# A change to a kernel

A Trainium2 kernel in Tile. Each change is traced through the code before it is run; then its result is given, and at the end why.

## The inputs

From the reference program:

~~~python
D_MODEL = 1024
BATCH = 1
SEQ = 1024
DEPTH = 2
PLE_DIM = 256
D_FF = 4 * D_MODEL
N_EVEN = (DEPTH + 1) // 2
N_ODD = DEPTH // 2
EPS = 1e-6
DIFF_DH = 64
DIFF_HEADS = D_MODEL // 256
DIFF_WIDTH = DIFF_HEADS * 2 * DIFF_DH
SWA_DH = 64
SWA_WIDTH = D_MODEL - DIFF_WIDTH
SWA_HEADS = SWA_WIDTH // SWA_DH
DILATED_CONFIGS = ((128, 1), (512, 4), (2048, 16))
Q_BLOCK = 128
SSM_GROUP_CH = 16
SSM_STATE = 64
SSM_WIDTH = D_MODEL // 2
SSM_GROUPS = SSM_WIDTH // SSM_GROUP_CH
CONV_WIDTH = D_MODEL - SSM_WIDTH
CONV_K = 3
EVEN_IN = 3 * DIFF_WIDTH + 3 * SWA_WIDTH
ODD_IN = SSM_WIDTH + 3 * CONV_WIDTH
kernel_name = 'hybrid_diffattn_dilated_s5_shortconv_trunk'
~~~

The reference program's inputs, by name, type and shape:

~~~text
x: float32 [1, 1024, 1024]
p: float32 [2, 1, 1024, 256]
norm_mix: float32 [2, 1024]
norm_mlp: float32 [2, 1024]
norm_ple: float32 [2, 1024]
w_mlp_in: float32 [2, 1024, 4096]
w_mlp_out: float32 [2, 4096, 1024]
w_ple_proj: float32 [2, 256, 1024]
w_ple_gate: float32 [2, 1024, 1024]
attn_w_in: float32 [1, 1024, 3072]
attn_w_out: float32 [1, 1024, 1024]
diff_lq1: float32 [1, 64]
diff_lk1: float32 [1, 64]
diff_lq2: float32 [1, 64]
diff_lk2: float32 [1, 64]
diff_sub_gain: float32 [1, 128]
rc_w_in: float32 [1, 1024, 2048]
rc_w_out: float32 [1, 1024, 1024]
ssm_lambda_re: float32 [1, 32, 64]
ssm_lambda_im: float32 [1, 32, 64]
ssm_log_dt: float32 [1, 32]
ssm_b_re: float32 [1, 32, 64, 16]
ssm_b_im: float32 [1, 32, 64, 16]
ssm_c_re: float32 [1, 32, 16, 64]
ssm_c_im: float32 [1, 32, 16, 64]
ssm_d: float32 [1, 32, 16]
ssm_w_glu: float32 [1, 512, 512]
conv_w: float32 [1, 3, 512]
norm_final: float32 [1024]
~~~

## The kernel

This version passes the check below. Parts that the changes do not touch are left out, as marked.

~~~python
import math
import concourse.bass as bass
import concourse.tile as tile
from concourse import mybir
from contextlib import ExitStack
F32 = mybir.dt.float32
F32R = mybir.dt.float32r
BF16 = mybir.dt.bfloat16
I32 = mybir.dt.int32
AF = mybir.ActivationFunctionType
ALU = mybir.AluOpType
PSUM = bass.MemoryType.PSUM
DRAM = bass.MemoryType.DRAM
LEFT, RIGHT = "left", "right"
P = 128
T = 1024
H = 512
D = 1024
KB = D // P
FB = 32
EPS = 1e-6
NEG = -1e30
class Weave:
# ... lines 24 to 27 left out
    def add(self, lane, wait, f):
        self.lanes.setdefault(lane, []).append((self.now + wait, f))
    def fill_one(self):
        c = next(self.fill, None)
        if c is None:
# ... lines 33 to 36 left out
    def drain(self, until):
        while not until():
            heads = sorted((l[0][0], n) for n, l in self.lanes.items() if l)
            due = heads and heads[0][0] <= self.now
            if (not due or self.filled < self.main) and self.fill_one():
                continue
            lane = heads[0][1]
            _, f = self.lanes[lane].pop(0)
# ... lines 45 to 51 left out
class Trunk:
    def __init__(self, tc, A):
        self.tc, self.nc, self.A = tc, tc.nc, A
        self.mx = None
        self.n_maps = 6
        self.post = self.chained = lambda *chain: None
        self.new = False
    def hi(self, out, in_, scale=1.0):
        self.nc.scalar.activation(out, in_, AF.Copy, scale=scale)
    def lo(self, out, full, hi):
        self.nc.vector.tensor_tensor(out, full, hi.bitcast(F32), ALU.subtract)
    def wtile(self, src, keep=None):
        raw = self.wp.tile([P, 1024], F32, tag="wr", bufs=2, name="wr")
        self.nc.sync.dma_start(raw, src)
        pool, n = (keep, KB - 3) if keep else (self.wp, 3)
        h = pool.tile([P, 1024], F32R, tag="wh", bufs=n, name="wh")
        l = pool.tile([P, 1024], F32R, tag="wl", bufs=n, name="wl")
        self.hi(h, raw)
        self.post(("a", 1024))
        self.weng.tensor_tensor(l, raw, h.bitcast(F32), ALU.subtract)
        return h, l
    def mm3(self, ps, L, R, first, last):
        mm = self.nc.tensor.matmul
        mm(ps, L[0], R[0], start=first, stop=False)
        mm(ps, L[0], R[1], start=False, stop=False)
        mm(ps, L[1], R[0], start=False, stop=last)
    def bank(self, w=H):
        pool = self.mp
        if self.mx is not None:
            pool = self.mp if self.bn % 8 < 2 else self.mx
            self.bn += 1
        t = pool.tile([P, 512], F32, tag="mm", name="mm")
        return t[:, :w]
    def rstd_split(self, acc, pool, width, tags, tags2=("z", "z", 4), bank=None):
        nc = self.nc
        ah = pool.tile([P, width], F32R, tag=tags[0], bufs=tags[2], name="rs_a")
        al = pool.tile([P, width], F32R, tag=tags[1], bufs=tags[2], name="rs_b")
        self.hi(ah, acc)
        self.lo(al, acc, ah)
        def sums(ps):
            nc.tensor.matmul(ps, self.ones, ah, start=True, stop=False)
            nc.tensor.matmul(ps, self.ones, al, start=False, stop=True)
        return self.rstd_of(sums, pool, width, tags2, bank or self.bank)
    def rstd_sum(self, accs, pool, width, tags, bank=None):
        def sums(ps):
            for a in accs:
                self.nc.tensor.matmul(ps, self.ones.bitcast(F32), a, start=a is accs[0], stop=a is accs[-1])
        return self.rstd_of(sums, pool, width, tags, bank or self.bank)
    def rstd_of(self, sums, pool, width, tags2, bank):
        nc = self.nc
        def fin(out, n_mean, eps, eng=nc.vector):
            ps = bank(width)
# ... lines 104 to 110 left out
            if eng is nc.vector:
# ... lines 112 to 118 left out
    def xsplit(self, h, g, xp):
        a = xp.tile([P, T], F32R, tag="xh", bufs=KB, name="xh")
        b = xp.tile([P, T], F32R, tag="xl", bufs=KB, name="xl")
        self.hi(a, h, scale=g)
        self.nc.vector.scalar_tensor_tensor(b, h, g, a.bitcast(F32), ALU.mult, ALU.subtract)
        return a, b
    def gain(self, i, k):
        return self.gains[:, i * KB + k : i * KB + k + 1]
    def run(self):
        tc, nc, A = self.tc, self.nc, self.A
        pool = tc.tile_pool
        with pool(name="w", bufs=1, side=LEFT) as self.wp, \
             pool(name="c", bufs=1, side=LEFT) as self.cp, \
             pool(name="dr", bufs=1, space=DRAM) as self.dp, \
             pool(name="mm0", bufs=2, space=PSUM) as self.mp, \
             tc.manual_schedule(engines={mybir.EngineType.PE}):
            self.log_exp()
            self.weng = nc.vector
            self.gains = self.cp.tile([P, 7 * KB], F32, name="gains")
            nc.sync.dma_start(self.gains, A["gains"])
            self.dram()
            nxt = ExitStack()
            xp = nxt.enter_context(pool(name="xs0", bufs=1, side=LEFT))
            for l in range(2):
                if l == 0:
                    self.attention(xp)
                with pool(name=f"md{l}", bufs=6, space=PSUM, reuse_waits="tile") as self.mx, ExitStack() as rs:
# ... lines 146 to 161 stand in the diff
                    if l == 0:
                        self.ple(l, xs, st, tp, xp)
                    else:
                        self.ple_last(xs, st, tp, xp)
                    self.mx = None
            nxt.close()
    def log_exp(self):
        self.tc.keep_in_program_order(self.nc.scalar.preload_act_table_set("natural_log_exp_and_others"))
    def consts(self):
        nc, A, cp = self.nc, self.A, self.cp
        self.ident = cp.tile([P, P], F32, name="ident")
        nc.sync.dma_start(self.ident, A["ident"])
        o = cp.tile([P, P], F32, name="o")
        nc.vector.memset(o, 1.0)
        self.ones = cp.tile([P, P], F32R, name="ones")
        self.hi(self.ones, o)
    def dram(self):
        dp = self.dp
        self.y_d = [[dp.tile([P, T], F32, name=f"y{k}{s}") for s in "hl"] for k in range(KB)]
# ... lines 181 to 186 stand in the diff
        ps = [self.bank() for _ in jobs]
        for k in kbs:
            for (w, xs, col, n), b in zip(jobs, ps):
                s = slice(n * H, n * H + H)
                wk = col(k)
                self.mm3(b, (wk[0], wk[1]), (xs[k][0][:, s], xs[k][1][:, s]), k == kbs[0], k == kbs[-1])
        return ps
    @staticmethod
    def cols(w):
        return lambda k: (w[0][:, k * P : k * P + P], w[1][:, k * P : k * P + P])
    def blocks(self, src, xs, count, kbs, out, lead=2, split=None, pre=()):
        m = 0
        while m < count:
            g = lead if m == 0 else 1
            ws = [pre[m + j] if m + j < len(pre) else self.wtile(src[m + j]) for j in range(g)]
            if m == 0 and split:
                jobs = [(w, self.cols(w), n, self.bank()) for w in ws for n in range(2)]
                for part in (kbs[:split], kbs[split:]):
                    for w, col, n, b in jobs:
                        s = slice(n * H, n * H + H)
                        for k in part:
                            self.mm3(b, col(k), (xs[k][0][:, s], xs[k][1][:, s]), k == kbs[0], k == kbs[-1])
                for j, (_, _, n, b) in enumerate(jobs):
                    out(j // 2, n, b)
                m += g
                continue
            jobs = [(w, xs, self.cols(w), n) for w in ws for n in range(2)]
# ... lines 214 to 216 left out
            else:
                for j, b in enumerate(self.chains(jobs, kbs)):
                    out(m + j // 2, j % 2, b)
            m += g
    def stats_new(self, acc, sq):
        return {"acc": None, "at": acc, "sq": sq}
    def stat_block(self, st, h):
        nc = self.nc
        if st["acc"] is None:
            st["acc"] = st["at"][0].tile([P, T], F32, tag=st["at"][1], bufs=st["at"][2], name="acc")
            nc.scalar.activation(st["acc"], h, AF.Square)
        else:
            sq = st["sq"][0].tile([P, T], F32, tag=st["sq"][1], bufs=st["sq"][2], name="sq")
            nc.scalar.activation(sq, h, AF.Square)
            nc.vector.tensor_tensor(st["acc"], st["acc"], sq, ALU.add)
    def rstd_full(self, st, rp, pool, n_z=4):
        r = rp.tile([P, T], F32, tag="rstd", bufs=1, name="rstd")
        hs = [slice(0, H), slice(H, T)]
        fs = [self.rstd_split(st["acc"][:, s], pool, H, ("z", "z", n_z), ("z", "z", n_z)) for s in hs]
        for f, s in zip(fs, hs):
            f(r[:, s], D, EPS)
        return r
    def y_load(self, xp, k):
        t = [xp.tile([P, T], F32R, tag=x, bufs=KB, name=x) for x in ("xh", "xl")]
# ... lines 241 to 243 left out
    def out_proj(self, l, xp, hp, xq, sp):
        nc, A = self.nc, self.A
        ws = []
        if l:
            ws = [self.wtile(A["w_out"][l * KB + j]) for j in range(3)]
            order = [4, 5, 6, 7, 0, 1, 2, 3]
        else:
            order = list(range(KB))
            self.ys = {}
        ys = self.ys
        for k in order:
            if k not in ys:
                self.y_load(xp, k)
        h, xs, st = {}, [], self.stats_new((sp, "acc", 1), (sp, "sq", 1) if l == 0 else (xp, "rstd", 1))
        def out(m, n, ps):
            if m not in h:
                h[m] = hp.tile([P, T], F32, tag="h", bufs=KB, name="h")
                nc.sync.dma_start(h[m], A["xT"][m] if l == 0 else self.h_d[m])
# ... lines 262 to 268 stand in the diff
    def mlp(self, l, h, xs, st, dp, hp, xq):
        nc, A = self.nc, self.A
        w1 = A["w_m1"][l * FB : (l + 1) * FB]
        nb = 5 if l == 0 else 6
        hid, nxs, nst, r = {}, [], self.stats_new((xq, "rstd", 1), (dp, "hl", nb)), []
        def up(fb, n, ps):
            if not r:
                if l:
                    self.log_exp()
                r.append(self.rstd_full(st, xq, dp))
                self.ss.close()
            s = slice(n * H, n * H + H)
            if fb not in hid:
                hid[fb] = [dp.tile([P, T], F32R, tag=x, bufs=nb, name=x) for x in ("hh", "hl")]
            z = dp.tile([P, H], F32, tag="z", bufs=4, name="z")
            nc.vector.tensor_tensor(z, ps, r[0][:, s], ALU.mult)
            nc.vector.scalar_tensor_tensor(z, z, 0.0, z, ALU.max, ALU.mult)
            self.hi(hid[fb][0][:, s], z)
            self.lo(hid[fb][1][:, s], z, hid[fb][0][:, s])
        def up_blocks(f0, f1, lead=1):
            self.blocks([w1[f] for f in range(f0, f1)], xs, f1 - f0, list(range(KB)), lambda m, n, ps: up(f0 + m, n, ps), lead)
        prep = self.s5_prep() if l == 0 else None
        up_blocks(0, 5, 2)
        for c in range(8):
            if prep:
                next(prep)
            for dp2 in range(4):
                w = self.wtile(A["w_m2"][(l * 8 + c) * 4 + dp2])
                for d in range(2):
                    m = 2 * dp2 + d
                    col = lambda k: tuple(w[j][:, (k - 4 * c) * 256 + d * P : (k - 4 * c) * 256 + d * P + P] for j in range(2))
                    for n in range(2):
                        s = slice(n * H, n * H + H)
                        ps = self.chains([(w, hid, col, n)], list(range(4 * c, 4 * c + 4)))[0]
                        nc.vector.tensor_tensor(h[m][:, s], ps, h[m][:, s], ALU.add)
                    if c == 7:
                        nc.sync.dma_start(self.h2_d[m], h[m])
                        nxs.append(self.xsplit(h[m], self.gain(3 * l + 2, m), xq))
                        self.stat_block(nst, h[m])
            for f in range(4 * c, 4 * c + 4):
                del hid[f]
            if c < 7:
                up_blocks(4 * c + 5, min(4 * c + 9, FB))
# ... lines 312 to 317 stand in the diff
        hn, nxs, st, ld, rs = {}, [], self.stats_new((xp, "rstd", 1), (tp, "sq", 1)), {}, []
        def out(m, n, ps):
            s = slice(n * H, n * H + H)
            if not rs:
                rs.append(self.rstd_full(st0, tp, tp))
            r = rs[0]
            if m not in ld:
                ld[m] = [tp.tile([P, T], F32, tag=x, bufs=n, name=x) for x, n in (("ho", 2), ("pp", 1))]
                nc.sync.dma_start(ld[m][0], self.h2_d[m])
                nc.sync.dma_start(ld[m][1], self.pp_d[l][m])
                hn[m] = tp.tile([P, T], F32, tag="hn", bufs=2, name="hn")
            z = tp.tile([P, H], F32, tag="z", bufs=4, name="z")
            nc.vector.tensor_tensor(z, ps, r[:, s], ALU.mult)
            nc.scalar.activation(z, z, AF.Sigmoid)
            nc.vector.tensor_tensor(z, z, ld[m][1][:, s], ALU.mult)
            ov = hn[m].rearrange("p (t c) -> p c t", t=8)[:, n * 64 : n * 64 + 64, :]
            v = lambda a: a.rearrange("p (c t) -> p c t", t=8)
            nc.vector.tensor_tensor(ov, v(z), v(ld[m][0][:, s]), ALU.add)
            if n:
                nc.sync.dma_start(self.h_d[m], hn[m])
                nxs.append(self.xsplit(hn[m], self.gain(3, m), xp))
                self.stat_block(st, hn[m])
        self.blocks(A["w_pg"][l * KB : (l + 1) * KB], xs, KB, list(range(KB)), out)
        self.st1, self.xs = st, nxs
    def ple_last(self, xs, st0, tp, wp):
        nc, A = self.nc, self.A
        ws, r, last, sq = {}, [], [], []
        he = tp.tile([P, KB * 256], F32, name="he", tag="he", bufs=1)
        def final(hn, acc, s, n):
# ... lines 347 to 350 left out
            else:
                self.log_exp()
# ... lines 353 to 360 left out
            for m in range(KB):
                nc.vector.scalar_tensor_tensor(hn[m], hn[m], self.gain(6, m), rf, ALU.mult, ALU.mult)
                nc.sync.dma_start(A["out"][m][:, s], hn[m])
        for t0, n in ((0, 512), (512, 256), (768, 256)):
            s = slice(t0, t0 + n)
            hn, acc = [], tp.tile([P, H], F32, tag="acc", bufs=2, name="acc")[:, :n]
            done, gate = {}, {}
            def products(m):
                if m not in ws:
                    ws[m] = self.wtile(A["w_pg"][KB + m], wp if m > 2 else None)
                done[m] = self.bank(n)
                for k in range(KB):
                    c = slice(k * P, k * P + P)
                    self.mm3(done[m], (ws[m][0][:, c], ws[m][1][:, c]), (xs[k][0][:, s], xs[k][1][:, s]), k == 0, k == KB - 1)
# ... lines 375 to 378 left out
            def add(m):
# ... lines 380 to 382 left out
                if m == 0:
                    nc.scalar.activation(acc, h, AF.Square)
                else:
                    sq.append(tp.tile([P, H], F32, tag="sq", bufs=3, name="sq")[:, :n])
                    nc.scalar.activation(sq[-1], h, AF.Square)
                    if t0 < 768 or m < KB - 3:
                        nc.vector.tensor_tensor(acc, acc, sq[-1], ALU.add)
                if t0 == 768 and m < 6:
                    nc.scalar.activation(h, h, AF.Copy, scale=self.gain(6, m))
                elif t0 == 768:
                    nc.gpsimd.tensor_scalar(h, h, self.gain(6, m), None, ALU.mult)
            pps = []
            for m in range(KB):
                pps.append(tp.tile([P, H], F32, tag="pp", bufs=3, name="pp")[:, :n])
                nc.sync.dma_start(pps[m], self.pp_d[1][m][:, s])
                if t0 < 768:
                    tag, w = ("hb", 256) if t0 else ("hn", H)
                    hn.append(tp.tile([P, w], F32, tag=tag, bufs=KB, name="hn")[:, :n])
                else:
                    hn.append(he[:, m * n : m * n + n])
                nc.sync.dma_start(hn[m], self.h2_d[m][:, s])
# ... lines 404 to 406 left out
                if not r:
                    r.append(self.rstd_full(st0, tp, tp))
                if m == 2 and last:
                    last.pop()()
# ... lines 411 to 414 left out
            last.append(lambda hn=hn, acc=acc, s=s, n=n: final(hn, acc, s, n))
        self.log_exp()
        last.pop()()
    def pexp(self, out, x, tmp):
        v = self.nc.vector
        n, f, p, i = tmp(), tmp(), tmp(), tmp(I32)
# ... lines 421 to 423 left out
        v.tensor_scalar(n, n, magic, None, ALU.subtract)
# ... lines 425 to 435 left out
    def sincos(self, so, co, x, tmp):
        v = self.nc.vector
        k, r, r2, s, c, q, e1, e2, e3 = [tmp() for _ in range(9)]
        magic = 12582912.0
        v.tensor_scalar(k, x, 0.6366197723675814, magic, ALU.mult, ALU.add)
        v.tensor_scalar(k, k, magic, None, ALU.subtract)
# ... lines 442 to 456 left out
        v.tensor_scalar(q, q, magic, None, ALU.subtract)
# ... lines 458 to 475 left out
    def s5_prep(self):
        nc, A, tc = self.nc, self.A, self.tc
        v = nc.vector
        G = 32
        with tc.tile_pool(name="prep", bufs=1, side=LEFT, reuse_waits="tile") as pr:
            cnt = [0]
            def keep(n, shape=(P, G), dt=F32):
                return pr.tile(list(shape), dt, name=n, tag=n, bufs=1)
            def tmp(dt=F32):
                return pr.tile([P, G], dt, name="tiny", tag="tiny", bufs=13)
# ... lines 486 to 493 left out
            self.pexp(dt, ld, tmp)
            x = tmp()
            v.tensor_tensor(x, lr, dt, ALU.mult)
            self.pexp(mag, x, tmp)
            x = tmp()
            v.tensor_tensor(x, li, dt, ALU.mult)
            self.sincos(sn, cs, x, tmp)
# ... lines 501 to 506 left out
            for n in (1, 2, 4):
# ... lines 508 to 514 left out
                v.tensor_tensor(dst[0], dst[0], v3(m), ALU.subtract)
# ... lines 516 to 519 left out
            for t in range(8):
                for j in range(2):
                    nc.scalar.copy(rv[j][:, t * G : (t + 1) * G], w(j, 7 - t))
            den, nr, cr, ci, y = tmp(), tmp(), keep("cr"), keep("ci"), tmp()
# ... lines 524 to 535 left out
            v.tensor_tensor(ci, ci, y, ALU.subtract)
# ... lines 537 to 542 left out
            for j in range(9):
                c2, s2, y = (tmp(), tmp(), tmp()) if j < 2 else (keep(f"rc{j}"), keep(f"rs{j}"), tmp())
# ... lines 545 to 547 left out
                v.tensor_tensor(c2, c2, y, ALU.subtract)
                v.scalar_tensor_tensor(s2, c, 2.0, s, ALU.mult, ALU.mult)
                rot.append((c2, s2))
# ... lines 551 to 568 left out
    def s5_quad(self, q, pr, pw, rv, cr, ci, rot, sgn, nsgn):
        nc, A = self.nc, self.A
# ... lines 571 to 575 left out
        raw = sm("bc")
# ... lines 577 to 590 left out
        def outer(out, tab, nt, X1, X2):
            m = big("om", nt * 64)
            sh = [P, 4, nt, 16]
# ... lines 594 to 606 left out
        ct, st = big("ct"), big("st")
        c3, s3 = [a.rearrange("p (g k) -> p g k", g=4) for a in (ct, st)]
        v.memset(c3[:, :, 0:1], 1.0)
        v.memset(s3[:, :, 0:1], 0.0)
        for j in range(7):
# ... lines 612 to 614 left out
            lo, hi = slice(0, n), slice(n, 2 * n)
# ... lines 616 to 646 left out
    def recurrent(self, xp):
        tc, nc, A = self.tc, self.nc, self.A
        with tc.tile_pool(name="rc", bufs=1, side=RIGHT, reuse_waits="tile") as self.ap:
# ... lines 650 to 668 left out
    def rc_run(self, xp):
        nc, A, ap = self.nc, self.A, self.ap
        v = nc.vector
        zt = lambda n="z": ap.tile([P, H], F32, name=n, tag="z", bufs=10)
# ... lines 673 to 683 left out
        def rt():
# ... lines 685 to 695 left out
        def uproj(sb, outer=False):
# ... lines 697 to 699 left out
            def mm(ps, t, k):
                c = slice((k % 4) * 256, (k % 4) * 256 + 256)
                s = slice(t * P, t * P + P)
                self.mm3(ps, (self.xs[k][0][:, s], self.xs[k][1][:, s]), (w[k // 4][0][:, c], w[k // 4][1][:, c]), k == 0, k == KB - 1)
            def out(ps, t):
                nc.scalar.activation(u4[:, :, t, :], ps.rearrange("p (g c) -> p g c", c=16), AF.Copy, scale=self.rT[:, t : t + 1])
# ... lines 706 to 780 left out
        for _ in uproj(0, True):
# ... lines 782 to 792 left out
        def quad(q):
# ... lines 794 to 808 left out
            def f_s():
# ... lines 810 to 815 left out
                S, t2 = zt("S"), zt("t2")
# ... lines 817 to 821 left out
                X = zt("X")
# ... lines 823 to 838 left out
            def f_y():
# ... lines 840 to 844 left out
                mm = nc.tensor.matmul
# ... lines 846 to 907 left out
        tc, nc, A = self.tc, self.nc, self.A
        with tc.tile_pool(name="at", bufs=1, side=RIGHT) as self.ap, \
# ... lines 910 to 916 left out
    def at_start(self, xp):
        nc, A, ap = self.nc, self.A, self.ap
        v = nc.vector
        w = {}
        self.xs = [[xp.tile([P, T], F32R, tag=t, bufs=KB, name=t) for t in ("xh", "xl")] for k in range(KB)]
        ps = {(x, n): (self.sp.tile([P, 512], F32, name="S", tag="S") if x == "k" else self.tp.tile([P, 512], F32, name="tp", tag="tp", bufs=2))
              for x in "kq" for n in range(2)}
        acc = [ap.tile([P, T], F32, name="acc", tag="p", bufs=self.n_maps) for _ in range(2)]
        both = [slice(0, H), slice(H, T)]
# ... lines 926 to 930 left out
        for k in range(KB):
            x = ap.tile([P, T], F32, name="x", tag=("k0", "k1", "p")[k % 3], bufs=(2, 2, self.n_maps)[k % 3])
            if k == 0:
                raw = self.wp.tile([P, 1024], F32, tag="wr", bufs=2, name="wr")
# ... lines 935 to 957 left out
        self.r0 = ap.tile([P, T], F32, name="rstd", tag="rstd", bufs=1)
# ... lines 959 to 962 left out
        banks = [lambda w: self.o_half(H), lambda w: self.sp.tile([P, 512], F32, name="S", tag="S")]
        rs = [self.rstd_sum([a[:, s] for a in acc], ap, H, ("z", "z", 4), b) for s, b in zip(both, banks)]
        for s, r in zip(both, rs):
            r(self.r0[:, s], D, EPS)
        for _ in range(8):
# ... lines 968 to 978 left out
    def ple_proj(self, l, m0, m1):
        nc, A, ap = self.nc, self.A, self.ap
        ps = []
        ms = range(m0, m1)
        w = {ms[0] // 4: self.wtile(A["w_pp"][2 * l + ms[0] // 4])}
        for k in range(2):
            raw = self.wp.tile([P, T], F32, tag="wr", bufs=2, name="praw")
# ... lines 986 to 1019 left out
        nc, A, cp = self.nc, self.A, self.cp
# ... lines 1021 to 1036 left out
    def qk_out(self, i, which, n, ps):
# ... lines 1038 to 1042 left out
        h = ap.tile([P, H], F32R, name="zh", tag="z", bufs=4)
        self.hi(h, z)
        l = ap.tile([P, H], F32R, name="zl", tag="z", bufs=4)
# ... lines 1046 to 1056 left out
        for j, (dst, a, b) in enumerate(out):
            c = j % 2
            me, ot = slice(64 * c, 64 * c + 64), slice(64 - 64 * c, 128 - 64 * c)
# ... lines 1060 to 1081 left out
        for tb in range(8):
# ... lines 1083 to 1098 left out
    def v_out(self, vc, tb, ps):
# ... lines 1100 to 1104 left out
        rt = self.rT0[:, tb : tb + 1]
# ... lines 1106 to 1109 left out
    def at_run(self, v0):
# ... lines 1111 to 1148 left out
        banks = {"S": [0.0] * 3, "tp": [0.0] * 2, "o": [0.0], "mm": [0.0] * 2}
        live, sdone = {}, {}
        def post(at, *chain):
            for e, n in chain:
                at = max(at + 0.13, free[e]) + (0.1 + n / 1200 if e == "a" else 0.07 + n / 960)
                free[e] = at
            return at
# ... lines 1156 to 1191 left out
            def f():
                cost = self.emit_s(u, live)
                t["maps"] += 1
                at = t["now"]
                for n in range(0, w, 512):
                    k = min(512, w - n)
                    at += 2 * k / 2400
                    e = post(at, ("d", k))
                    take("S", e)
                e = post(e, ("a", w))
                if i < 4 and c:
                    self.combine(u, live)
                    t["maps"] -= 1
                    e = post(e, ("d", 1), ("d", 1), ("d", w))
                if c or i >= 4:
                    sdone[st, c, qb] = e + 0.13
                if qb == 7 and c:
                    state["s"] = i + 1
                return cost
            return when, i, f
        def t_tasks(st, c):
            i, qp = st
            box = {}
            def mk_t(kp):
# ... lines 1216 to 1220 left out
                def f():
                    if kp == 0:
                        box["maps"] = [live.pop((i, c or 0, qb)) for qb in (2 * qp, 2 * qp + 1)]
                    u = self.trans(box["maps"], qp, kp)
                    wd = 384 if kp == qp else 512
                    at = urgent(t["now"] + 0.43, ("a", wd), ("d", wd)) + 0.13
                    take("tp", at)
                    t["th"] += 1
                    lanes["pv"].append(((lambda: max(at, banks["o"][0] if kp == 0 else 0.0)), i, mk_pv(kp, u)))
                    if kp == qp:
                        t["maps"] -= 2
                    return 0.43
                return when, i, f
            def mk_pv(kp, u):
                def f():
                    if kp == 0:
                        box["o"] = self.o_half()
                    self.pvu(i, c or 0, qp, kp, u, box["o"])
                    t["th"] -= 1
                    cost = 0.64 if i < 4 else 0.43
                    if kp == qp:
                        at = t["now"] + cost
                        if i < 4:
                            sq = self.out_a(st, box["o"], live)
                            e = urgent(at, ("a", 256), ("a", 256))
                            take("o", e)
                            add_u(e, i, sq)
                        else:
                            bc = self.out_b(st, c, box["o"], live)
                            e = urgent(at, ("a", 256), ("d", 256))
                            take("o", e)
                            if c:
                                add_u(e, i, bc)
                        if qp == 3 and c != 0:
                            state["pv"] = i
                    return cost
                return f
            return [mk_t(kp) for kp in range(qp + 1)]
        def add_u(e, i, f):
            def u():
                nxt = f()
                at = t["now"] + 0.25
                if nxt:
                    at = urgent(at, *[("d", 2)] * 3, ("a", 2), ("a", 2), *[("d", 2)] * 4)
                    add_u(at, i, nxt)
                else:
                    at = post(at, ("d", 256))
                    post(at, ("a", 256), ("d", 256))
                take("S", at)
                return 0.25
            lanes["u"].append(((lambda: max(e + 0.13, banks["S"][0])), i, u))
        for st in steps:
# ... lines 1273 to 1275 left out
        self.post = lambda *chain: post(t["now"], *chain)
        self.chained = chained
        while any(lanes.values()):
            due = {x: lanes[x][0][0]() if lanes[x] else None for x in lanes}
            lane = next((x for x in ('t', 'pv', 's', 'u') if due[x] is not None and due[x] <= t["now"]), None)
            if (lane is None or t["fill"] < t["main"] - 2.0) and fill_step():
                continue
            if lane is None:
                due = {x: lanes[x][0][0]() if lanes[x] else None for x in lanes}
                lane = min((x for x in lanes if due[x] is not None), key=lambda x: due[x])
                if fill_due() < due[lane] and fill_step(True):
                    continue
            run_one(lane)
        self.post = self.chained = lambda *chain: None
        while step() is not None:
            pass
    def o_half(self, w=256):
        if self.o2 is None:
# ... lines 1294 to 1300 left out
    def emit_s(self, u, live):
        nc, ap = self.nc, self.ap
        i, c, qb, st = u
# ... lines 1304 to 1309 left out
        q = slice(qb % 4 * P, qb % 4 * P + P)
# ... lines 1311 to 1313 left out
        for n in range((w + 511) // 512):
            k = slice(n * 512, min(w, n * 512 + 512))
            S = self.sp.tile([P, 512], F32, name="S", tag="S")[:, : k.stop - k.start]
# ... lines 1317 to 1325 left out
        live[i, c, qb] = pt
# ... lines 1327 to 1329 left out
        i, c, qb, st = u
# ... lines 1331 to 1337 left out
    def trans(self, maps, qp, kp):
# ... lines 1339 to 1341 left out
        for kb in (2 * kp, 2 * kp + 1):
            off = (kb % 2) * 256
            js = (0, 1) if 2 * qp >= kb else (1,)
            for n, j in enumerate(js):
                nc.tensor.transpose(tps[:, off + n * P : off + n * P + P], maps[j][:, kb * P : kb * P + P], self.ident)
            spans.append((kb, off, len(js) * P))
# ... lines 1348 to 1350 left out
        with self.tc.high_priority():
            self.hi(th[:, :wd], tps[:, :wd])
            self.lo(tl[:, :wd], tps[:, :wd], th[:, :wd])
        return th, tl, spans
    def pvu(self, i, c, qp, kp, unit, o):
        nc = self.nc
        th, tl, spans = unit
        for kb, off, n in spans:
            q = slice(off, off + n)
            oq = o[:, 256 - n : 256]
            first, fin = kb == 0, kb == 2 * qp + 1
            v = self.vt[i // 2, kb]
            if i < 4:
                h0 = (i % 2) * 256
                self.mm3(oq, (v[:, h0 : h0 + 128], v[:, h0 + 128 : h0 + 256]), (th[:, q], tl[:, q]), first, fin)
            else:
                h0 = ((i % 2) * 2 + c) * 128
                vv = v[:, h0 : h0 + 128]
                nc.tensor.matmul(oq, vv, th[:, q], start=first, stop=False)
                nc.tensor.matmul(oq, vv, tl[:, q], start=False, stop=fin)
    def out_a(self, st, o, live):
# ... lines 1372 to 1374 left out
        ob = ap.tile([P, 256], F32, name="ob", tag="ob", bufs=2)
        sq = ap.tile([P, 256], F32, name="sq2", tag="z", bufs=4)
        with self.tc.high_priority():
            nc.scalar.copy(ob, o)
            nc.scalar.activation(sq, o, AF.Square)
        tiny = lambda n: ap.tile([P, 2], F32, name=n, tag="tiny", bufs=6)
        def sums():
            ps = self.sp.tile([P, 512], F32, name="S", tag="S")
# ... lines 1383 to 1396 left out
            def scale():
                ps = self.spread([f[:, j : j + 1].to_broadcast([P, P]) for j in range(2)])
                y = ap.tile([P, 256], F32, name="y", tag="y", bufs=1)
                v.scalar_tensor_tensor(y, ob, self.sg, ps, ALU.mult, ALU.mult)
# ... lines 1401 to 1403 left out
    def out_b(self, st, c, o, live):
# ... lines 1405 to 1409 left out
        with self.tc.high_priority():
            t = ap.tile([64, 256], F32, name="of", tag="ob", bufs=2)
            nc.scalar.copy(t, o[64:128])
# ... lines 1413 to 1418 left out
        d = ap.tile([P, 256], F32, name="rden", tag="ob", bufs=2)
        nc.scalar.copy(d.rearrange("p (q d) -> p q d", d=64), den.unsqueeze(2).to_broadcast([P, 4, 64]))
# ... lines 1421 to 1425 left out
    def spread(self, fs):
        ps = self.sp.tile([P, 512], F32, name="S", tag="S")[:, :256]
        for j, f in enumerate(fs):
            self.nc.tensor.matmul(ps[:, j * P : j * P + P], f, self.ident, start=True, stop=True)
        return ps
    def y_out(self, st, y):
# ... lines 1432 to 1435 left out
        self.hi(yh, y)
        self.lo(yl, y, yh)
        s = slice(qp * 256, qp * 256 + 256)
        nc.sync.dma_start(self.y_d[i][0][:, s], yh.bitcast(F32))
        nc.sync.dma_start(self.y_d[i][1][:, s], yl.bitcast(F32))
def mtiles(w):
    k, m = w.shape
    return w.reshape(k // P, P, m // P, P).transpose(2, 1, 0, 3).reshape(m // P, P, k)
def host(I):
    import numpy as np
    f = lambda n: np.asarray(I[n])
    c = np.ascontiguousarray
    A = {}
    A["xT"] = c(f("x")[0].T).reshape(KB, P, T)
    g = [f("norm_mix")[0], f("norm_mlp")[0], f("norm_ple")[0], f("norm_mix")[1], f("norm_mlp")[1], f("norm_ple")[1], f("norm_final")]
    A["gains"] = c(np.stack(g).reshape(7 * KB, P).T)
    A["ident"] = np.eye(P, dtype=np.float32)
# ... lines 1453 to 1455 left out
        q0 = (0 if i < 4 else 1536) + (i % 4) * P
        qk += [w[:, q0 : q0 + P], w[:, q0 + 512 : q0 + 512 + P]]
    A["w_in0"] = c(np.stack([mtiles(b)[0] for b in qk]))
    v = []
    for vc in range(4):
        v0 = (1024 if vc < 2 else 2560) + (vc % 2) * 256
        v.append(w[:, v0 : v0 + 256].reshape(2, 4, P, 256).transpose(0, 2, 1, 3).reshape(2, P, 1024))
    A["w_v0"] = c(np.concatenate(v))
    d = np.arange(P)[:, None] + 896 - np.arange(T)[None, :]
    ta = np.where(d >= 0, 0.0, NEG)
    cnt = (d <= 128).astype(int) + ((d % 4 == 0) & (d <= 512)) + (d % 16 == 0)
    tb = np.where((d >= 0) & (cnt > 0), 8.0 * np.log(np.maximum(cnt, 1)), NEG)
# ... lines 1468 to 1474 stand in the diff
    gb, gc, xt = [mtiles(w[:, 512 + j * 512 : 1024 + j * 512]) for j in range(3)]
    A["w_c"] = c(np.stack([x[j] for j in range(4) for x in (gc, xt, gb)]))
    A["w_glu"] = c(f("ssm_w_glu")[0].reshape(4, P, 2, 256).transpose(2, 1, 0, 3)).reshape(2, P, 1024)
    A["conv_w"] = c(f("conv_w")[0].reshape(3, 4, P).transpose(2, 0, 1)).reshape(P, 12)
    lam = np.stack([f("ssm_lambda_re")[0].T, f("ssm_lambda_im")[0].T, np.broadcast_to(f("ssm_log_dt")[0], (64, 32))], 1)
    A["s5_lam"] = c(np.concatenate([lam, lam])).reshape(P, 96)
    br, bi = [f(n)[0].transpose(1, 0, 2) for n in ("ssm_b_re", "ssm_b_im")]
    cr, ci = [f(n)[0].transpose(2, 0, 1) for n in ("ssm_c_re", "ssm_c_im")]
    bc = np.stack([np.concatenate(x) for x in ((br, bi), (bi, br), (cr, ci), (ci, cr))], 1)
    A["s5_bc"] = c(bc.reshape(P, 4, 8, 64).transpose(2, 0, 1, 3)).reshape(8, P, 256)
    A["s5_d"] = c(f("ssm_d")[0].T)
    A["sgn"] = np.concatenate([-np.ones((64, 1)), np.ones((64, 1))]).astype(np.float32)
    pt = f("p")[:, 0].transpose(0, 2, 1)
    A["pT"] = c(np.stack([pt[0], pt[1].reshape(256, P, 8).transpose(0, 2, 1).reshape(256, T)])).reshape(2, 2, P, T)
    A["w_pp"] = c(f("w_ple_proj").reshape(2, 2, P, 2, 512).transpose(0, 3, 2, 1, 4)).reshape(4, P, 1024)
    l = np.stack([f(n)[0] for n in ("diff_lq1", "diff_lk1", "diff_lq2", "diff_lk2")]).reshape(1, 256)
    A["lqk"] = c(np.broadcast_to(l, (P, 256)))
    A["sub_gain"] = c(f("diff_sub_gain")[0].reshape(P, 1))
    return A
def kernel(**inputs):
    import numpy as np
    import concourse.bacc as bacc
    from concourse.bass_utils import run_bass_kernel_spmd
    arrays = host(inputs)
    nc = bacc.Bacc("TRN2", target_bir_lowering=False, num_devices=1)
    A = {n: nc.dram_tensor(n, a.shape, mybir.dt.from_np(a.dtype), kind="ExternalInput").ap() for n, a in arrays.items()}
# ... lines 1501 to 1504 left out
    y = got.reshape(D, 8, P).transpose(2, 1, 0).reshape(1, T, D)
    return np.ascontiguousarray(y)
~~~

## The check

Each version is built for the chip and then run in the instruction-level simulator with its race detector on. The run must end, and the outputs must be finite and agree with the reference within bounds. A version can fail by a data race, a semaphore race, a deadlock, NaN or inf, wrong values, a read of memory that it has not written, or a refusal by the build. The simulator fills memory that was never written with NaN and refuses most reads of bytes that still belong to an earlier tile. Tile gives a tile its slot at its first write; tiles of one tag take their slots in the order in which the code first writes them, while other ready work may be reordered; a deadlock over slots is found when the kernel is built.

## Change 1, to the kernel above

~~~diff
--- before.py
+++ after.py
@@ -146,16 +146,30 @@
                     self.bn = 0
                     if l == 1:
                         self.recurrent(xp)
-                    xq = rs.enter_context(pool(name=f"xq{l}", bufs=1, side=RIGHT, reuse_waits="tile"))
-                    hs = ExitStack()
-                    hp = hs.enter_context(pool(name=f"h{l}", bufs=1, side=RIGHT, reuse_waits="tile"))
-                    self.ss = ExitStack()
-                    sp = self.ss.enter_context(pool(name=f"st{l}", bufs=1, side=RIGHT, reuse_waits="tile"))
-                    h, xs, st = self.out_proj(l, xp, hp, xq, sp)
-                    nxt.close()
-                    with pool(name=f"hid{l}", bufs=1, side=LEFT, reuse_waits="tile") as dp:
-                        xs, st = self.mlp(l, h, xs, st, dp, hp, xq)
-                    hs.close()
+                    hs, self.ss = ExitStack(), ExitStack()
+                    if l == 0:
+                        xq = rs.enter_context(pool(name=f"xq{l}", bufs=1, side=RIGHT, reuse_waits="tile"))
+                        hp = hs.enter_context(pool(name=f"h{l}", bufs=1, side=RIGHT, reuse_waits="tile"))
+                        sp = self.ss.enter_context(pool(name=f"st{l}", bufs=1, side=RIGHT, reuse_waits="tile"))
+                        h, xs, st = self.out_proj(l, xp, hp, xq, sp)
+                        nxt.close()
+                        with pool(name=f"hid{l}", bufs=1, side=LEFT, reuse_waits="tile") as dp:
+                            xs, st = self.mlp(l, h, xs, st, dp, hp, xq)
+                        hs.close()
+                    else:
+                        hp = hs.enter_context(pool(name=f"h{l}", bufs=1, side=RIGHT, reuse_waits="tile"))
+                        sp = self.ss.enter_context(pool(name=f"st{l}", bufs=1, side=RIGHT, reuse_waits="tile"))
+                        h, xs, st = self.out_proj(l, xp, hp, None, sp)
+                        nxt.close()
+                        with pool(name=f"xo{l}", bufs=1, side=LEFT, reuse_waits="tile") as xo:
+                            X = self.up_operands(l, h, st, sp, xo)
+                            self.ss.close()
+                            hs.close()
+                            with pool(name=f"up{l}", bufs=1, side=RIGHT, reuse_waits="tile") as up:
+                                self.mlp_up(l, X, up)
+                        xq = rs.enter_context(pool(name=f"xq{l}", bufs=1, side=RIGHT, reuse_waits="tile"))
+                        with pool(name=f"dn{l}", bufs=1, side=LEFT, reuse_waits="tile") as dn:
+                            xs, st = self.mlp_down(l, dn, xq)
                     nxt = ExitStack()
                     xp = nxt.enter_context(pool(name=f"xs{l + 1}", bufs=1, side=LEFT, reuse_waits="tile"))
                     tp = rs.enter_context(pool(name=f"pl{l}", bufs=1, side=RIGHT, reuse_waits="tile"))
@@ -181,6 +195,10 @@
         self.pp_d = [[dp.tile([P, T], F32, name=f"pp{l}{m}") for m in range(KB)] for l in range(2)]
         self.s5_d = [[dp.tile([P, 512], F32, name=f"s5_{q}_{j}") for j in range(8)] for q in range(8)]
         self.g_d = [[dp.tile([P, T], F32, name=f"g{k}{s}") for s in "hl"] for k in range(4)]
+        self.h1_d = [dp.tile([P, T], F32, name=f"ha{k}") for k in range(KB)]
+        self.o1_d = [dp.tile([P, 1024], F32, name=f"oa{g}") for g in range(8)]
+        self.o2_d = [dp.tile([P, 2048], F32, name=f"ob{g}") for g in range(8)]
+        self.o4_d = [dp.tile([P, 4096], F32, name=f"ot{g}") for g in range(8)]
         self.h2_d = [dp.tile([P, T], F32, name=f"hm{k}") for k in range(KB)]
         self.h_d = [dp.tile([P, T], F32, name=f"h{k}") for k in range(KB)]
     def chains(self, jobs, kbs):
@@ -262,7 +280,10 @@
             s = slice(n * H, n * H + H)
             nc.vector.tensor_tensor(h[m][:, s], ps, h[m][:, s], ALU.add)
             if n:
-                xs.append(self.xsplit(h[m], self.gain(3 * l + 1, m), xq))
+                if xq is None:
+                    nc.sync.dma_start(self.h1_d[m], h[m])
+                else:
+                    xs.append(self.xsplit(h[m], self.gain(3 * l + 1, m), xq))
                 self.stat_block(st, h[m])
         self.blocks(A["w_out"][l * KB : (l + 1) * KB], ys, KB, order, out, 2 if l == 0 else 3, None if l == 0 else 4, ws)
         return h, xs, st
@@ -312,6 +333,215 @@
         if prep:
             for _ in prep:
                 pass
+        return nxs, nst
+    def split(self, full, pool, tags, bufs):
+        w = full.shape[-1]
+        h, l = [pool.tile([P, w], F32R, tag=t, bufs=bufs, name=t) for t in tags]
+        self.hi(h, full)
+        self.lo(l, full, h)
+        return h, l
+    def up_operands(self, l, h, st, sp, xo):
+        nc = self.nc
+        v = nc.vector
+        lt, rt = slice(0, H), slice(H, T)
+        if l:
+            self.log_exp()
+        r = self.rstd_full(st, sp, sp)
+        X = {}
+        def norm(k, s):
+            v.scalar_tensor_tensor(h[k][:, s], h[k][:, s], self.gain(3 * l + 1, k), r[:, s], ALU.mult, ALU.mult)
+        def put(p, k, full):
+            X[p, k] = self.split(full, xo, (f"x{p}{k}h", f"x{p}{k}l"), 1)
+        for k in range(4):
+            norm(k, lt)
+            put(1, k, h[k][:, lt])
+        for k in range(4):
+            norm(k + 4, lt)
+            put(2, k, h[k + 4][:, lt])
+        for k in range(4):
+            a, b = h[k], h[k + 4]
+            norm(k, rt)
+            norm(k + 4, rt)
+            t1, t2 = [sp.tile([P, H], F32, tag="t", bufs=4, name=f"t{j}") for j in range(2)]
+            v.tensor_tensor(t1, a[:, rt], a[:, lt], ALU.subtract)
+            v.tensor_tensor(t2, b[:, rt], t1, ALU.subtract)
+            put(6, k, t2)
+            put(5, k, t1)
+            v.tensor_tensor(b[:, lt], b[:, lt], t2, ALU.subtract)
+        for k in range(4):
+            a, b = h[k], h[k + 4]
+            v.tensor_tensor(a[:, rt], b[:, rt], a[:, rt], ALU.subtract)
+            put(7, k, a[:, rt])
+            put(3, k, b[:, rt])
+        for k in range(4):
+            put(4, k, h[k + 4][:, lt])
+        return X
+    def mlp_up(self, l, X, up):
+        nc, A = self.nc, self.A
+        v = nc.vector
+        lt, rt = slice(0, H), slice(H, T)
+        tt = v.tensor_tensor
+        tmp = lambda n: up.tile([P, H], F32, tag="u", bufs=4, name=n)
+        def pair(mp):
+            raw = []
+            for j in range(2):
+                raw.append(self.wp.tile([P, 1024], F32, tag="wr", bufs=2, name="wr"))
+                nc.sync.dma_start(raw[j], A["w_m1"][l * FB + 2 * mp + j])
+            a11, a12, a21, a22 = [raw[j // 2][:, (j % 2) * H : (j % 2) * H + H] for j in range(4)]
+            w = {}
+            def put(ps, ops):
+                for j, p in enumerate(ps):
+                    w[p] = [o[:, j * H : j * H + H] for o in ops]
+            put((1, 2), self.split(raw[0], self.wp, ("wh", "wl"), 3))
+            s12, s34 = [up.tile([P, 1024], F32, tag="sf", bufs=2, name=f"sf{j}") for j in range(2)]
+            tt(s12[:, lt], a21, a22, ALU.add)
+            tt(s12[:, rt], s12[:, lt], a11, ALU.subtract)
+            put((5, 6), self.split(s12, up, ("sh", "sl"), 2))
+            tt(s34[:, lt], a11, a21, ALU.subtract)
+            tt(s34[:, rt], a12, s12[:, rt], ALU.subtract)
+            put((7, 3), self.split(s34, up, ("sh", "sl"), 2))
+            put((4,), self.split(a22, up, ("ah", "al"), 2))
+            bank, c = {}, {}
+            z1, z2 = [up.tile([P, 1024], F32, tag="zp", bufs=3, name=f"z{j}") for j in range(2)]
+            g, e = mp // 2, mp % 2
+            def mm(p, k):
+                b = {1: 1, 2: 1, 6: 6, 5: 5, 3: 5, 7: 7, 4: 7}[p]
+                if b not in bank:
+                    bank[b] = self.bank()
+                ks = slice(k * P, k * P + P)
+                self.mm3(bank[b], [o[:, ks] for o in w[p]], X[p, k], k == 0 and p == b, k == 3)
+            def out(p):
+                if p == 1:
+                    c["u1"] = tmp("u1")
+                    nc.scalar.copy(c["u1"], bank[1])
+                elif p == 6:
+                    c["u2"] = tmp("u2")
+                    tt(c["u2"], bank[6], c["u1"], ALU.add)
+                elif p == 2:
+                    nc.scalar.activation(z1[:, lt], bank[1], AF.Relu)
+                elif p == 5:
+                    c["u5"] = tmp("u5")
+                    tt(c["u5"], bank[5], c["u2"], ALU.add)
+                elif p == 7:
+                    tt(z2[:, rt], bank[7], c["u5"], ALU.add)
+                elif p == 3:
+                    tt(z1[:, rt], bank[5], c["u2"], ALU.add)
+                    nc.scalar.activation(z1[:, rt], z1[:, rt], AF.Relu)
+                    nc.scalar.activation(z1, z1, AF.Square)
+                    nc.sync.dma_start(self.o1_d[g][:, e * H : e * H + H], z1[:, lt])
+                else:
+                    tt(z2[:, lt], bank[7], c["u2"], ALU.add)
+                    nc.scalar.activation(z2, z2, AF.Relu)
+                    nc.scalar.activation(z2, z2, AF.Square)
+                    two = lambda d: d.rearrange("p (b e t) -> p b e t", e=2, t=H)[:, :, e, :]
+                    both = lambda t: t.rearrange("p (b t) -> p b t", t=H)
+                    nc.sync.dma_start(two(self.o2_d[g]), both(z2))
+                    ta, tb = [up.tile([P, 1024], F32, tag="tt", bufs=2, name=f"tt{j}") for j in range(2)]
+                    tt(ta[:, lt], z1[:, rt], z1[:, lt], ALU.subtract)
+                    tt(ta[:, rt], z2[:, rt], ta[:, lt], ALU.subtract)
+                    tt(tb[:, lt], z2[:, rt], z1[:, rt], ALU.subtract)
+                    tt(tb[:, rt], z2[:, lt], ta[:, rt], ALU.subtract)
+                    for j, t in enumerate((ta, tb)):
+                        nc.sync.dma_start(two(self.o4_d[g])[:, 2 * j : 2 * j + 2], both(t))
+            return mm, out
+        first = [pair(0), pair(1)]
+        for p in (1, 2, 6, 5, 7, 3, 4):
+            if p == 1:
+                for k in range(4):
+                    for mm, _ in first:
+                        mm(p, k)
+                for _, out in first:
+                    out(p)
+                continue
+            for mm, out in first:
+                for k in range(4):
+                    mm(p, k)
+                out(p)
+        for mp in range(2, FB // 2):
+            mm, out = pair(mp)
+            for p in (1, 6, 2, 5, 7, 3, 4):
+                for k in range(4):
+                    mm(p, k)
+                out(p)
+    def mlp_down(self, l, dn, xq):
+        nc, A = self.nc, self.A
+        tt = nc.vector.tensor_tensor
+        lt, rt = slice(0, H), slice(H, T)
+        z_d = {1: (self.o1_d, 0), 2: (self.o2_d, 0), 3: (self.o2_d, 1), 5: (self.o4_d, 0), 6: (self.o4_d, 1), 7: (self.o4_d, 2), 4: (self.o4_d, 3)}
+        def a(x, y, g):
+            t = dn.tile([P, 1024], F32, tag="raw", bufs=5, name="raw")
+            nc.sync.dma_start(t, A["w_m2"][((l * 8 + g) * 2 + x - 1) * 2 + y - 1])
+            return t
+        def zop(p, g):
+            t = dn.tile([P, 1024], F32, tag="zr", bufs=3, name="zr")
+            d, j = z_d[p]
+            nc.sync.dma_start(t, d[g][:, j * 1024 : j * 1024 + 1024])
+            return self.split(t, dn, ("zh", "zl"), 3)
+        def wop(full):
+            return self.split(full, self.wp, ("wh", "wl"), 3)
+        def prod(banks, w, z, first, last):
+            for j in range(4):
+                for e in range(2):
+                    c = slice(e * H + j * P, e * H + j * P + P)
+                    s = slice(e * H, e * H + H)
+                    self.mm3(banks[j], [o[:, c] for o in w], [o[:, s] for o in z], first and e == 0, last and e == 1)
+        four = lambda: [self.bank() for _ in range(4)]
+        sf = lambda n: dn.tile([P, 1024], F32, tag="sf", bufs=2, name=n)
+        u = [dn.tile([P, H], F32, tag=f"u{j}", bufs=1, name="u") for j in range(4)]
+        h, nxs, nst = [], [], self.stats_new((xq, "rstd", 1), (dn, "zr", 3))
+        def post(m):
+            nc.sync.dma_start(self.h2_d[m], h[m])
+            nxs.append(self.xsplit(h[m], self.gain(3 * l + 2, m), xq))
+            self.stat_block(nst, h[m])
+        b1 = four()
+        for p in (1, 2):
+            for g in range(8):
+                w = wop(a(1, p, g))
+                prod(b1, w, zop(p, g), p == 1 and g == 0, g == 7)
+                if p == 1 and g in (3, 4):
+                    for m in range(g * 4 - 12, g * 4 - 8):
+                        h.append(dn.tile([P, T], F32, tag=f"h{m}", bufs=1, name="h"))
+                        nc.sync.dma_start(h[m], self.h1_d[m])
+            for j in range(4):
+                if p == 1:
+                    nc.scalar.copy(u[j], b1[j])
+                else:
+                    tt(h[j][:, lt], b1[j], h[j][:, lt], ALU.add)
+        b6, b5 = four(), four()
+        for g in range(8):
+            a21, a22, a11 = a(2, 1, g), a(2, 2, g), a(1, 1, g)
+            s1 = sf("s1")
+            tt(s1, a21, a22, ALU.add)
+            tt(a11, s1, a11, ALU.subtract)
+            prod(b6, wop(a11), zop(6, g), g == 0, g == 7)
+            prod(b5, wop(s1), zop(5, g), g == 0, g == 7)
+        for j in range(4):
+            tt(u[j], b6[j], u[j], ALU.add)
+        for j in range(4):
+            tt(h[4 + j][:, rt], b5[j], h[4 + j][:, rt], ALU.add)
+        b7 = four()
+        for g in range(8):
+            a11, a21, a12, a22 = a(1, 1, g), a(2, 1, g), a(1, 2, g), a(2, 2, g)
+            s3 = sf("s3")
+            tt(s3, a11, a21, ALU.subtract)
+            prod(b7, wop(s3), zop(7, g), g == 0, g == 7)
+            tt(a12, s3, a12, ALU.add)
+            tt(a12, a12, a22, ALU.subtract)
+            prod(b5, wop(a12), zop(3, g), False, g == 7)
+        for j in range(4):
+            tt(h[j][:, rt], u[j], h[j][:, rt], ALU.add)
+            tt(u[j], b7[j], u[j], ALU.add)
+            for s in (lt, rt):
+                tt(h[4 + j][:, s], u[j], h[4 + j][:, s], ALU.add)
+        for j in range(4):
+            tt(h[j][:, rt], b5[j], h[j][:, rt], ALU.add)
+            post(j)
+        b4 = four()
+        for g in range(8):
+            prod(b4, wop(a(2, 2, g)), zop(4, g), g == 0, g == 7)
+        for j in range(4):
+            tt(h[4 + j][:, lt], b4[j], h[4 + j][:, lt], ALU.add)
+            post(4 + j)
         return nxs, nst
     def ple(self, l, xs, st0, tp, xp):
         nc, A = self.nc, self.A
@@ -1468,7 +1698,9 @@
     A["tab"] = np.stack([ta, tb]).astype(np.float32)
     A["w_out"] = c(np.concatenate([mtiles(f("attn_w_out")[0]), mtiles(f("rc_w_out")[0])]))
     A["w_m1"] = c(np.concatenate([mtiles(x) for x in f("w_mlp_in")]))
-    A["w_m2"] = c(f("w_mlp_out").reshape(2, 8, 4, P, 4, 256).transpose(0, 1, 4, 3, 2, 5)).reshape(64, P, 1024)
+    w2 = f("w_mlp_out")
+    w2 = [c(w2[0].reshape(8, 4, P, 4, 256).transpose(0, 3, 2, 1, 4)), c(w2[1].reshape(8, 2, 2, P, 2, 4, P).transpose(0, 4, 2, 3, 1, 5, 6))]
+    A["w_m2"] = c(np.concatenate([x.reshape(32, P, 1024) for x in w2]))
     A["w_pg"] = c(np.concatenate([mtiles(x) for x in f("w_ple_gate")]))
     w = f("rc_w_in")[0]
     A["w_u"] = c(np.concatenate([w[:, j * 256 : j * 256 + 256].reshape(2, 4, P, 256).transpose(0, 2, 1, 3).reshape(2, P, 1024) for j in range(2)]))
~~~

### Trace

1. Hunks in order.
   - `run`: for `l == 1`, pool `xq1` opens late, and new pools `xo1` (LEFT), `up1` (RIGHT) and `dn1` (LEFT) are used. The `l == 0` path keeps its order.
   - `dram`: adds `h1_d`, `o1_d`, `o2_d` and `o4_d`.
   - `out_proj`: with `xq is None` it stores `h[m]` to `h1_d[m]` instead of calling `xsplit`.
   - After `mlp`: adds `split`, `up_operands` (operands `X[p, k]`), `mlp_up` (tags `u`, `sf`, `sh`, `sl`, `ah`, `al`, `zp`, `tt`; four banks per pair) and `mlp_down` (tags `raw`, `zr`, `zh`, `zl`, `sf`, `u0..3`, `h0..7`).
   - `host`: the second layer's `w_m2` gets a new layout.

2. Is the seven-product algebra right in `mlp_up`? Blocks: a11 and a12 are the halves of `raw[0]`, a21 and a22 those of `raw[1]`.
   - Weights: `s12` left is a21+a22 (S1), right is S1-a11 (S2). `s34` left is a11-a21 (S3), right is a12-S2 (S4).
   - Operands: `X[5]` is b12-b11, `X[6]` is b22-T1, `X[7]` is b22-b12, and `X[4]` is b21-T2, the negative of the usual T4.
   - Results: `z1[:, lt]` is P1+P2. `z1[:, rt]` is bank 5 (P5+P3) plus U2. `z2[:, rt]` is P7+P5+U2. `z2[:, lt]` is bank 7 (P7+P4) plus U2.
   All four are right with that sign.

3. Are `X` operands overwritten before being split? `b[:, lt]` becomes b21-T2 only after `put(2, k, h[k + 4][:, lt])`. `a[:, rt]` becomes T3 only after `t1` has read it. Values are consistent, and each `X[p, k]` of the 28 is written once.

4. Does `mlp_down` match its data? `o4_d[g]` blocks 0..3 receive T1, T2, T3, -T4, and `z_d` maps 5, 6, 7, 4 to 0, 1, 2, 3. `o2_d` blocks 0 and 1 are z21 and z22, used for p=2 and p=3. The reshape `(8, 2, 2, P, 2, 4, P)` moved by `(0, 4, 2, 3, 1, 5, 6)` gives g, x, y, P, e, j, P, which is the index `((l * 8 + g) * 2 + x - 1) * 2 + y - 1` with column `e * H + j * P`. `a12` ends as S3+a12-a22 = a12-S2. The layout agrees, so no wrong value comes from here.

5. PSUM accumulation. `start` is `k == 0 and p == b`, so p=2, 3 and 4 continue their bank. The Trainium skill states that `last_mm` has no observable effect and that a matmul without `first_mm` adds where the bit is set. Reads between (`u1` from bank 1) are ordered by Tile's tracking. Each accumulating group owns a whole bank tile.

6. Bank supply. `first` takes banks 1,1,6,6,5,5,7,7: eight in a row, of which two satisfy `self.bn % 8 < 2` (pool `mm0`, 2 slots) and six go to `md1` (6 slots). Eight live banks fit whatever the phase of `bn`.

7. Space in the `up1` phase, in bytes per partition. `xo1`: 28 x 2 x 2048 = 114,688. `w`: 8 tiles x 4096 = 32,768. `up1`: u 8192, sf 8192, sh 8192, sl 8192, ah 4096, al 4096, zp 12,288, tt 8192 = 61,440. Sum 208,896. Printed constants add 224 + 3 x 512 = 1760, giving 210,656 against about 212,992 usable. Other `c` tiles lie in left-out lines, so the exact margin cannot be formed. The `dn1` phase: raw 20,480, zr, zh, zl 12,288 each, sf 8192, u 8192, h 32,768 = 106,496; `xq1` 69,632; `w` 32,768; again 208,896. The printed tiles do not exceed the space.

8. Tag `zp`, 3 slots. First writes: z1(0), z1(1) at p=2, then z2(0), z2(1) at p=7. z2(1) needs z1(0)'s slot, which is released after pair 0's `ta` and `tb` at p=4. Does PE stall on it first? PE runs p=3 for both pairs and p=4 for pair 0, none of which needs z2(1). Vector work that is ready may overtake the waiting write, so z1(0) can be freed. Only pair 1's p=4 waits for z2(1), and it comes later. This place can proceed.

9. Tag `u`, 4 slots: u1(0), u1(1), u2(0), u2(1), then u5(0) and u5(1) take the u1 slots, each freed by its own u2. Four live at most.

10. Tags `sh` and `sl`, 2 slots each. Every pair writes two tiles of each: `put((5, 6), self.split(s12, up, ("sh", "sl"), 2))` and `put((7, 3), self.split(s34, up, ("sh", "sl"), 2))`. `first = [pair(0), pair(1)]` therefore makes four before any product, with first-write order s12(0), s34(0), s12(1), s34(1). The first two fill both slots. s12(1) must wait for s12(0) or s34(0) to be released.

11. When can s12(0) be released? It holds `w[5]` and `w[6]` of pair 0, so after pair 0's p=6 and p=5. s34(0) holds `w[7]` and `w[3]`, so later still. The loop is `for p in (1, 2, 6, 5, 7, 3, 4)` with `for mm, out in first` inside. The PE sequence by hand: p=1 both pairs interleaved; p=2 pair 0, pair 1; p=6 pair 0 (reads s12(0)); p=6 pair 1 (reads s12(1)); p=5 pair 0 (last read of s12(0)).

12. Could p=5 of pair 0 overtake p=6 of pair 1? The whole of `run` sits under `tc.manual_schedule(engines={mybir.EngineType.PE})`, so the tensor engine takes the order written; only other engines' ready work moves. Then p=6 pair 1 waits for the write of s12(1), that write waits for an `sh` slot, the slot waits for p=5 pair 0, and that sits behind p=6 pair 1 on PE. The `sl` tag has the same cycle. Nothing outside PE reads s12(0) beyond `self.lo`, so no other release breaks it.

13. Do the other weight tags behave differently? `wh` and `wl` have 3 slots and hold one tile per pair; `ah` and `al` have 2 slots with one per pair. `wr` and `sf` are released by Scalar and Vector work that comes before the blocked split. Only `sh` and `sl` carry two tiles per pair. The steady loop from mp=2 handles one pair at a time and would be sound with two slots.

14. In `mlp_down`, `raw` has 5 slots for at most 4 tiles per trip, `zr` 3, and b5 reuses b1's bank positions after the `tt` on `h`. b7 takes b6's positions after the `u` additions. No second cycle is seen.

15. Weighing: the values check out and the space fits on the printed tiles, with some risk from unseen constants. The cycle of steps 10 to 12 involves fixed first-write order and fixed PE order, so it holds on every schedule. The forecast is that the build reports a deadlock over the `sh`/`sl` slots when `mlp_up` starts its first two pairs.

Verdict before the run: it deadlocks (chance of passing: 8 in 100).

### Result

The version deadlocked.

~~~text
DeadlockException: Deadlock detected!
Tile sh_16684 (needed by I-16686, InstActivation from kernel.py::60) is waiting for a slot of tag 'sh' (without tag= or offset=, a tile's tag is its name) of pool 'up1' (bufs=2); all of that tag's slots are held by sh_16656, sh_16662.
Tile wr_17064 (needed by I-17065, InstDMACopy from kernel.py::389) is waiting for a slot of tag 'wr' (without tag= or offset=, a tile's tag is its name) of pool 'w' (bufs=2); all of that tag's slots are held by wr_16924, wr_16926.
Tile ah_16946 (needed by I-16948, InstActivation from kernel.py::60) is waiting for a slot of tag 'ah' (without tag= or offset=, a tile's tag is its name) of pool 'up1' (bufs=2); all of that tag's slots are held by ah_16666, ah_16694.
Tile sf0_16932 (needed by I-16934, InstTensorTensor from kernel.py::397) is waiting for a slot of tag 'sf' of pool 'up1' (bufs=2); all of that tag's slots are held by sf0_16680, sf1_16681.
If the tiles on a line above must be live at the same time, raise bufs= for their tag or give some of them another tag.
  line 1734, in kernel: with tile.TileContext(nc) as tc:
~~~

## Trying a fix

Steps 10 to 12 found it: `sh_16656` and `sh_16662` are pair 0's two tiles, and `sh_16684` is pair 1's first, written by `self.hi`. The waits on `wr`, `ah` and `sf` belong to pairs 2 and 3, behind it. Reordering the products needs no extra space.

~~~diff
--- before.py
+++ after.py
@@ -446,13 +446,11 @@
             return mm, out
         first = [pair(0), pair(1)]
-        for p in (1, 2, 6, 5, 7, 3, 4):
-            if p == 1:
-                for k in range(4):
-                    for mm, _ in first:
-                        mm(p, k)
-                for _, out in first:
-                    out(p)
-                continue
-            for mm, out in first:
+        for k in range(4):
+            for mm, _ in first:
+                mm(1, k)
+        for _, out in first:
+            out(1)
+        for mm, out in first:
+            for p in (2, 6, 5, 7, 3, 4):
                 for k in range(4):
                     mm(p, k)
~~~

Pair 0 now finishes products 6, 5, 7 and 3 before pair 1 asks for `s12` or `s34`, so both `sh` and `sl` slots come free without waiting on later PE work. The first two pairs still use eight banks; `zp` order becomes z1(0), z2(0), z1(1), z2(1), within three slots. No bytes are added. The remaining risk is a fault in `mlp_down`, the space total or the numeric bounds that the deadlock hid. Chance of passing: 84 in 100.

The patched version stopped with an error in the simulator.

~~~text
RuntimeError: I-16730: start=False matmul into mm_16700 outside an open accumulation group in that PSUM bank (none started, already stopped, or the data belongs to another group): missing start=True?
~~~

### A second try, on top of the first

The first fault is gone: the build finished, and a second fault that the deadlock hid now shows in the simulator. By the order of the code, `mm_16700` is likely pair 0's bank 1. Product 1 ends there with `k == 3` as stop, `u1` is copied out, and product 2 follows with `start` false because of `k == 0 and p == b`. Its group is already stopped. Banks 5 and 7 repeat the slip with products 3 and 4, as do `b1` and `b5` in `mlp_down`. The change's bank sharing set it off; step 5 judged only the chip's bits. Each product needs its own started group, and the earlier sum is then added outside PSUM. This also avoids reading a bank whose group is still open.

~~~diff
--- before.py
+++ after.py
@@ -410,5 +410,5 @@
                     bank[b] = self.bank()
                 ks = slice(k * P, k * P + P)
-                self.mm3(bank[b], [o[:, ks] for o in w[p]], X[p, k], k == 0 and p == b, k == 3)
+                self.mm3(bank[b], [o[:, ks] for o in w[p]], X[p, k], k == 0, k == 3)
             def out(p):
                 if p == 1:
@@ -419,5 +419,6 @@
                     tt(c["u2"], bank[6], c["u1"], ALU.add)
                 elif p == 2:
-                    nc.scalar.activation(z1[:, lt], bank[1], AF.Relu)
+                    tt(z1[:, lt], bank[1], c["u1"], ALU.add)
+                    nc.scalar.activation(z1[:, lt], z1[:, lt], AF.Relu)
                 elif p == 5:
                     c["u5"] = tmp("u5")
@@ -425,6 +426,7 @@
                 elif p == 7:
                     tt(z2[:, rt], bank[7], c["u5"], ALU.add)
+                    tt(c["u2"], bank[7], c["u2"], ALU.add)
                 elif p == 3:
-                    tt(z1[:, rt], bank[5], c["u2"], ALU.add)
+                    tt(z1[:, rt], bank[5], c["u5"], ALU.add)
                     nc.scalar.activation(z1[:, rt], z1[:, rt], AF.Relu)
                     nc.scalar.activation(z1, z1, AF.Square)
@@ -496,5 +498,5 @@
             for g in range(8):
                 w = wop(a(1, p, g))
-                prod(b1, w, zop(p, g), p == 1 and g == 0, g == 7)
+                prod(b1, w, zop(p, g), g == 0, g == 7)
                 if p == 1 and g in (3, 4):
                     for m in range(g * 4 - 12, g * 4 - 8):
@@ -506,4 +508,5 @@
                 else:
                     tt(h[j][:, lt], b1[j], h[j][:, lt], ALU.add)
+                    tt(h[j][:, lt], u[j], h[j][:, lt], ALU.add)
         b6, b5 = four(), four()
         for g in range(8):
@@ -518,4 +521,5 @@
         for j in range(4):
             tt(h[4 + j][:, rt], b5[j], h[4 + j][:, rt], ALU.add)
+            tt(h[j][:, rt], b5[j], h[j][:, rt], ALU.add)
         b7 = four()
         for g in range(8):
@@ -526,5 +530,5 @@
             tt(a12, s3, a12, ALU.add)
             tt(a12, a12, a22, ALU.subtract)
-            prod(b5, wop(a12), zop(3, g), False, g == 7)
+            prod(b5, wop(a12), zop(3, g), g == 0, g == 7)
         for j in range(4):
             tt(h[j][:, rt], u[j], h[j][:, rt], ALU.add)
~~~

Every product now opens and closes its own group, and Tile makes each restart wait for the reads of the old sum. `u1` carries P1, `u5` carries P5+U2, and `u2` becomes P7+U2 before product 4. In `mlp_down`, P1 comes from `u` and P5 goes into `h` early. The `u` tag keeps at most four live tiles and no bytes are added. The numeric bounds and other code not yet reached remain the risk. Chance of passing: 85 in 100.

The patched version passed the check.

The pass confirms the reordering and the separate groups together, in the check only, as the patched version was not run on a chip. The patch cures both faults for the check. `pair(1)` still asks for its `sh` and `sl` slots before any product, contrary to the wording of the first try; the reorder only puts pair 0's last reads of those slots ahead of pair 1's first reads on PE. It gives up the pairs' alternation after p=1 and the sums carried on in banks, with extra Vector additions instead. "Each product needs its own started group" is too strong: the pass shows that separate groups cure the fault, not that each product needs one.

## Why change 1 failed

Two rules decide the case. A tile's slot comes back only after its last read, and `tc.manual_schedule(engines={mybir.EngineType.PE})` holds that read to code order; so the last read of a slot's holder must precede, on PE, the first read of the tile that waits for the slot. Before the change, `up_blocks(0, 5, 2)` prepared at most two weight blocks ahead, one tile each, in three `wh` slots.

The second rule is the simulator's: a matmul issued as here with `start=False` needs an accumulation group still open in its bank. Before the change, `chains` started a group at `kbs[0]`, stopped it at `kbs[-1]`, and its callers read the bank afterwards. By the Trainium skill's PSUM page, on trn2 the stop flag changes nothing and a matmul without `first_mm` adds where the bit is set, so this second refusal is the check's.

On a chip. The build stops while the instructions are being ordered, so no program exists and nothing reaches a chip.

The trace in hindsight. The forecast of a deadlock was right; steps 10 to 12 decided it.

Step 5 is right about the chip's bits, but it did not settle the check. The simulator refused the continued groups, a second fault that the deadlock hid, and the weighing in step 15 missed it.

Step 13 is false on `sf`: "released by Scalar and Vector work that comes before the blocked split". The blocked splits of `s12` and `s34` themselves read those tiles, and the message shows pair 1's two `sf` tiles held. In written order it is false on `wr` too: `tt(s34[:, rt], a12, s12[:, rt], ALU.subtract)` and `self.split(a22, up, ("ah", "al"), 2)` read the raw tiles after the split of `s12`; they can overtake it only because they do not depend on it. "Only `sh` and `sl` carry two tiles per pair" is also false: `wr`, `sf`, `zp` and `tt` carry two.

The sums of step 7 recount correctly, but its margin rested on left-out constants. The message names no `sl` tile, so step 12's "same cycle" for `sl` follows from the code, not from the message. The patched version ran `mlp_down` to the end. It changed the `zp` write order, so it did not test step 8's order.

To carry over. When a change prepares operands for several work items before the products that read them, count the tiles per slot tag against `bufs`. Then check on the manually ordered engine that the last read of each earlier tile comes before the first read of the tile that needs its slot. For the simulator, check also whether any matmul with `start=False` follows the stop of its group, as products 2, 3 and 4 did here.
